# Gate/up phase of the feed-forward layer: step list with weights converted two products ahead, all engines in written order

A Trainium2 kernel in Tile, reviewed for correctness before it was run.

## The reference

~~~python
import jax, jax.numpy as jnp
from jax import lax
import numpy as np
D_MODEL = 1024
BATCH = 1
SEQ = 1024
DEPTH = 1
MLA_HEADS = 8
Q_LORA_RANK = 256
KV_LORA_RANK = 128
QK_NOPE_DIM = 64
QK_ROPE_DIM = 32
V_HEAD_DIM = 64
MLA_SCALE = (QK_NOPE_DIM + QK_ROPE_DIM) ** -0.5
Q_BLOCK = 128
RET_HEADS = 8
RET_HEAD_DIM = 64
RET_CHUNK = 128
D_MIX = MLA_HEADS * V_HEAD_DIM + RET_HEADS * RET_HEAD_DIM
D_FF = 2816
ROPE_THETA = 10000.0
EPS = 1e-6
IN_SIZES = (Q_LORA_RANK, KV_LORA_RANK, QK_ROPE_DIM,
            RET_HEADS * RET_HEAD_DIM, RET_HEADS * RET_HEAD_DIM,
            RET_HEADS * RET_HEAD_DIM, RET_HEADS * RET_HEAD_DIM)
D_IN = sum(IN_SIZES)
SPLIT_POINTS = tuple(int(s) for s in np.cumsum(IN_SIZES)[:-1])
kernel_name = "hybrid_mla_retention_macaron_encoder"
def rms_norm(x, g):
    xf = x.astype(jnp.float32)
    y = xf * lax.rsqrt(jnp.mean(xf * xf, axis=-1, keepdims=True) + EPS)
    return (y * g.astype(jnp.float32)).astype(x.dtype)
def swiglu(x, w_gate, w_up, w_down):
    return (jax.nn.silu(x @ w_gate) * (x @ w_up)) @ w_down
def rope(x, pos_f):
    half = x.shape[-1] // 2
    inv = ROPE_THETA ** (-jnp.arange(half, dtype=jnp.float32) / half)
    ang = pos_f[..., None] * inv
    cos = jnp.cos(ang)[:, :, None, :]
    sin = jnp.sin(ang)[:, :, None, :]
    x1 = x[..., :half].astype(jnp.float32)
    x2 = x[..., half:].astype(jnp.float32)
    return jnp.concatenate([x1 * cos - x2 * sin, x1 * sin + x2 * cos], axis=-1).astype(x.dtype)
def mla_group(c_q, c_kv, k_pe_raw, pos_f, q_norm, w_uq, kv_norm, w_ukv):
    B, S, _ = c_q.shape
    H = MLA_HEADS
    q = (rms_norm(c_q, q_norm) @ w_uq).reshape(B, S, H, QK_NOPE_DIM + QK_ROPE_DIM)
    q_nope = q[..., :QK_NOPE_DIM]
    q_pe = rope(q[..., QK_NOPE_DIM:], pos_f)
    kv = (rms_norm(c_kv, kv_norm) @ w_ukv).reshape(B, S, H, QK_NOPE_DIM + V_HEAD_DIM)
    k_nope = kv[..., :QK_NOPE_DIM]
    v = kv[..., QK_NOPE_DIM:]
    k_pe = rope(k_pe_raw[:, :, None, :], pos_f)[:, :, 0]
    nb = S // Q_BLOCK
    def block(args):
        qn, qp = args
        s = (jnp.einsum('bqhd,bkhd->bhqk', qn, k_nope).astype(jnp.float32)
             + jnp.einsum('bqhr,bkr->bhqk', qp, k_pe).astype(jnp.float32))
        p = jax.nn.softmax(s * MLA_SCALE, axis=-1)
        return jnp.einsum('bhqk,bkhd->bqhd', p.astype(v.dtype), v)
    qn_b = q_nope.reshape(B, nb, Q_BLOCK, H, QK_NOPE_DIM).swapaxes(0, 1)
    qp_b = q_pe.reshape(B, nb, Q_BLOCK, H, QK_ROPE_DIM).swapaxes(0, 1)
    out = lax.map(block, (qn_b, qp_b))
    return out.swapaxes(0, 1).reshape(B, S, H * V_HEAD_DIM)
def retention_scan(q, k, v, log_gamma, inclusive):
    B, S, H, d = q.shape
    C = RET_CHUNK
    nc = S // C
    idx = jnp.arange(C, dtype=jnp.float32)
    rel = idx[:, None] - idx[None, :]
    mask = (rel >= 0) if inclusive else (rel > 0)
    d_inner = jnp.where(mask[None], jnp.exp(log_gamma[:, None, None] * jnp.maximum(rel, 0.0)[None]), 0.0)
    q_dec = jnp.exp(log_gamma[None, :] * (idx[:, None] + 1.0))
    k_dec = jnp.exp(log_gamma[None, :] * (C - 1.0 - idx)[:, None])
    c_dec = jnp.exp(log_gamma * C)
    def to_chunks(t):
        return t.reshape(B, nc, C, H, d).swapaxes(0, 1)
    def step(state, inp):
        qc, kc, vc = inp
        s = jnp.einsum('bihd,bjhd->bhij', qc, kc) * d_inner
        inner = jnp.einsum('bhij,bjhe->bihe', s, vc)
        cross = jnp.einsum('bihd,bhde->bihe', qc * q_dec[None, :, :, None], state)
        state = (state * c_dec[None, :, None, None]
                 + jnp.einsum('bjhd,bjhe->bhde', kc * k_dec[None, :, :, None], vc))
        return state, inner + cross
    state0 = jnp.zeros((B, H, d, d), jnp.float32)
    _, out = lax.scan(step, state0, (to_chunks(q), to_chunks(k), to_chunks(v)))
    return out.swapaxes(0, 1).reshape(B, S, H, d)
def retention_group(r_q, r_k, r_v, r_g, pos_f, decay_fwd, decay_bwd):
    B, S, _ = r_q.shape
    shp = (B, S, RET_HEADS, RET_HEAD_DIM)
    q = rope(r_q.reshape(shp), pos_f).astype(jnp.float32)
    k = rope(r_k.reshape(shp), pos_f).astype(jnp.float32) * (RET_HEAD_DIM ** -0.5)
    v = r_v.reshape(shp).astype(jnp.float32)
    lg_f = jax.nn.log_sigmoid(decay_fwd.astype(jnp.float32))
    lg_b = jax.nn.log_sigmoid(decay_bwd.astype(jnp.float32))
    fwd = retention_scan(q, k, v, lg_f, True)
    bwd = jnp.flip(retention_scan(jnp.flip(q, 1), jnp.flip(k, 1), jnp.flip(v, 1), lg_b, False), 1)
    o = fwd + bwd
    mu = jnp.mean(o, axis=-1, keepdims=True)
    var = jnp.mean(jnp.square(o - mu), axis=-1, keepdims=True)
    o = ((o - mu) * lax.rsqrt(var + EPS)).reshape(B, S, RET_HEADS * RET_HEAD_DIM)
    return (jax.nn.silu(r_g.astype(jnp.float32)) * o).astype(r_q.dtype)
def setup_inputs(seed: int = 0) -> dict:
    key = jax.random.key(seed)
    ks = jax.random.split(key, 24)
    f32 = jnp.float32
    def w(k, shape, fan_in):
        return jax.random.normal(k, shape, f32) * (fan_in ** -0.5)
    def gain(k, shape):
        return 1.0 + 0.02 * jax.random.normal(k, shape, f32)
    L = DEPTH
    offset = jax.random.randint(ks[1], (BATCH, 1), 0, 4096, dtype=jnp.int32)
    positions = offset + jnp.arange(SEQ, dtype=jnp.int32)[None, :]
    decay_init = jnp.asarray(np.log(2.0 ** (5.0 + np.arange(RET_HEADS)) - 1.0), f32)
    return {
        "x": jax.random.normal(ks[0], (BATCH, SEQ, D_MODEL), f32),
        "positions": positions,
        "ffn1_norm": gain(ks[2], (L, D_MODEL)),
        "ffn1_w_gate": w(ks[3], (L, D_MODEL, D_FF), D_MODEL),
        "ffn1_w_up": w(ks[4], (L, D_MODEL, D_FF), D_MODEL),
        "ffn1_w_down": w(ks[5], (L, D_FF, D_MODEL), D_FF),
        "mix_norm": gain(ks[6], (L, D_MODEL)),
        "w_in": w(ks[7], (L, D_MODEL, D_IN), D_MODEL),
        "q_norm": gain(ks[8], (L, Q_LORA_RANK)),
        "w_uq": w(ks[9], (L, Q_LORA_RANK, MLA_HEADS * (QK_NOPE_DIM + QK_ROPE_DIM)), Q_LORA_RANK),
        "kv_norm": gain(ks[10], (L, KV_LORA_RANK)),
        "w_ukv": w(ks[11], (L, KV_LORA_RANK, MLA_HEADS * (QK_NOPE_DIM + V_HEAD_DIM)), KV_LORA_RANK),
        "ret_decay_fwd": decay_init[None, :] + 0.05 * jax.random.normal(ks[12], (L, RET_HEADS), f32),
        "ret_decay_bwd": decay_init[None, :] + 0.05 * jax.random.normal(ks[13], (L, RET_HEADS), f32),
        "w_o": w(ks[14], (L, D_MIX, D_MODEL), D_MIX),
        "ffn2_norm": gain(ks[15], (L, D_MODEL)),
        "ffn2_w_gate": w(ks[16], (L, D_MODEL, D_FF), D_MODEL),
        "ffn2_w_up": w(ks[17], (L, D_MODEL, D_FF), D_MODEL),
        "ffn2_w_down": w(ks[18], (L, D_FF, D_MODEL), D_FF),
        "final_norm": gain(ks[19], (D_MODEL,)),
    }
def reference(x, positions, ffn1_norm, ffn1_w_gate, ffn1_w_up, ffn1_w_down, mix_norm, w_in,
              q_norm, w_uq, kv_norm, w_ukv, ret_decay_fwd, ret_decay_bwd, w_o,
              ffn2_norm, ffn2_w_gate, ffn2_w_up, ffn2_w_down, final_norm):
    pos_f = positions.astype(jnp.float32)
    h = x
    for l in range(DEPTH):
        h = h + 0.5 * swiglu(rms_norm(h, ffn1_norm[l]), ffn1_w_gate[l], ffn1_w_up[l], ffn1_w_down[l])
        n = rms_norm(h, mix_norm[l])
        proj = n @ w_in[l]
        c_q, c_kv, k_pe, r_q, r_k, r_v, r_g = jnp.split(proj, SPLIT_POINTS, axis=-1)
        a = mla_group(c_q, c_kv, k_pe, pos_f, q_norm[l], w_uq[l], kv_norm[l], w_ukv[l])
        r = retention_group(r_q, r_k, r_v, r_g, pos_f, ret_decay_fwd[l], ret_decay_bwd[l])
        h = h + jnp.concatenate([a, r], axis=-1) @ w_o[l]
        h = h + 0.5 * swiglu(rms_norm(h, ffn2_norm[l]), ffn2_w_gate[l], ffn2_w_up[l], ffn2_w_down[l])
    return rms_norm(h, final_norm)
_drawn_inputs = setup_inputs
def setup_inputs(seed=0):
    import zlib
    import numpy as np
    out = dict(_drawn_inputs(seed))
    spreads = {}
    factors = {'ffn1_norm': 5.535,
     'mix_norm': 3.334,
     'q_norm': 8.0,
     'kv_norm': 8.0,
     'ffn2_norm': 7.746,
     'final_norm': 2.835}
    for name, (base, spread) in spreads.items():
        noise = np.random.default_rng([zlib.crc32(name.encode()), seed]).standard_normal(out[name].shape)
        drawn = base * np.exp(spread * noise) if base else spread * noise
        out[name] = __import__('jax').numpy.asarray(drawn.astype(out[name].dtype))
    for name, factor in factors.items():
        out[name] = (out[name] * factor).astype(out[name].dtype)
    return out
~~~

## The kernel before

This version passed the check below.

Parts that the change does not touch are left out, as marked.

~~~python
import math
from contextlib import ExitStack
import numpy as np
import concourse.bass as bass
import concourse.tile as tile
from concourse import mybir
from concourse.bass_utils import run_bass_kernel_spmd
from concourse.masks import make_identity
from concourse._compat import with_exitstack
F32 = mybir.dt.float32
F32R = mybir.dt.float32r
BF16 = mybir.dt.bfloat16
I32 = mybir.dt.int32
AF = mybir.ActivationFunctionType
ALU = mybir.AluOpType
AX = mybir.AxisListType
PSUM = bass.MemoryType.PSUM
P = 128
S = 1024
NT = S // P
D = 1024
ND = D // P
DFF = 2816
NF = DFF // P
HA, HR, HD = 8, 8, 64
QL, KVL, RD = 256, 128, 32
QH = HD + RD
NC0 = QL + KVL + RD
C = 256
NCK = S // C
EPS = 1e-6
SCALE = QH ** -0.5
THETA = 10000.0
NROPE = 32
# ... lines 35 to 43 left out
def gap(pool, kb):
    pool.tile([P, kb * 256], F32, name="gap")
def fill_up(pool, size):
    pool.tile([P, size // 4], F32, name="fill", bufs=1)
class Layer:
    def __init__(self, ctx, tc):
        self.tc, self.nc, self.ctx, self.tctx = tc, tc.nc, ctx, ExitStack()
    def split(self, src, hi, lo, eng=None, scale=1.0):
        nc = self.nc
        eng = eng or nc.vector
        if scale == 1.0:
            nc.scalar.copy(out=hi, in_=src)
        else:
            nc.scalar.activation(out=hi, in_=src, func=AF.Copy, scale=scale)
        if scale == 1.0:
            eng.tensor_tensor(out=lo, in0=src, in1=hi.bitcast(F32), op=ALU.subtract)
        else:
            nc.vector.scalar_tensor_tensor(out=lo, in0=src, scalar=scale, in1=hi.bitcast(F32),
                                     op0=ALU.mult, op1=ALU.subtract)
    def rsqrt(self, pool, ss, mult, k, tag, later=False):
        v = self.nc.vector
        a = pool.tile([P, 4, k], F32, name=tag)
        x, y, t, w = (a[:, i] for i in range(4))
        ops = [
            lambda: v.tensor_scalar(out=x, in0=ss, scalar1=mult, scalar2=EPS,
                                    op0=ALU.mult, op1=ALU.add),
            lambda: v.tensor_scalar(out=t.bitcast(I32), in0=x.bitcast(I32), scalar1=1,
                                    scalar2=None, op0=ALU.logical_shift_right),
            lambda: v.tensor_scalar(out=y.bitcast(I32), in0=t.bitcast(I32), scalar1=-1.0,
                                    scalar2=float(0x5F3759DF), op0=ALU.mult, op1=ALU.add),
            lambda: v.tensor_scalar(out=w, in0=x, scalar1=-0.5, scalar2=None, op0=ALU.mult)]
        for _ in range(3):
            if k == 1:
                ops.append(lambda: v.scalar_tensor_tensor(out=t, in0=y, scalar=y, in1=w,
                                                          op0=ALU.mult, op1=ALU.mult))
            else:
                ops.append(lambda: v.tensor_tensor(out=t, in0=y, in1=y, op=ALU.mult))
                ops.append(lambda: v.tensor_tensor(out=t, in0=t, in1=w, op=ALU.mult))
            ops.append(lambda: v.scalar_tensor_tensor(out=y, in0=t, scalar=1.5, in1=y,
                                                      op0=ALU.add, op1=ALU.mult))
        if later:
# ... lines 85 to 93 left out
    def row_squares(self, pool, t, junk):
        nc = self.nc
        s2 = pool.tile([P, 2], F32, name="s2")
# ... lines 97 to 100 left out
        ss = pool.tile([P, 1], F32, name="ss")
        nc.vector.tensor_tensor(out=ss, in0=s2[:, 0:1], in1=s2[:, 1:2], op=ALU.add)
        return ss
    def norm_parts(self, gbc, alloc, x, early):
# ... lines 105 to 111 left out
        def stats(c, later=False):
            if early:
                junk = [self.ps.tile([P, S], F32, name="mm") for _ in range(2)]
            else:
                xns[c] = alloc()
                junk = [xns[c][:, i] for i in range(2)]
            ss = self.small.tile([P, 2], F32, name="ss2", bufs=4)
# ... lines 119 to 124 left out
        def scale(c, half):
# ... lines 126 to 130 left out
            for i in range(2):
                h, r = self.h[:, 2 * c + i, hs], rs[c][:, i:i + 1]
                if half:
                    nc.gpsimd.tensor_tensor(out=xn[:, i, hs], in0=h, in1=gbc[:, hs], op=ALU.mult)
                    v.tensor_scalar(out=xn[:, i, hs], in0=xn[:, i, hs], scalar1=r, scalar2=None,
                                    op0=ALU.mult)
                else:
                    v.scalar_tensor_tensor(out=xn[:, i, hs], in0=h, scalar=r, in1=gbc[:, hs],
                                           op0=ALU.mult, op1=ALU.mult)
                some(1)
        def turn(c, q):
            ps = self.ps.tile([P, 2, 2, P], F32, name="tp")
# ... lines 143 to 151 left out
    def gain_rows(self, pool, gain):
        gbc = pool.tile([P, D], F32, name="gbc", bufs=1)
        self.nc.sync.dma_start(out=gbc, in_=gain.partition_broadcast(P))
        return gbc
    def x_tiles(self, pool):
        return [pool.tile([P, 2, 2, S], F32R, name=f"x{i}") for i in range(ND // 2)]
# ... lines 158 to 161 left out
    def start(self, x):
        nc, tc = self.nc, self.tc
        keep = self.ctx.enter_context(tc.tile_pool(name="keep", bufs=1))
        fill_up(keep, 480)
        self.small = self.ctx.enter_context(tc.tile_pool(name="small", bufs=2))
        self.ps = self.ctx.enter_context(tc.tile_pool(name="ps", bufs=2, space=PSUM))
        fill_up(self.ctx.enter_context(tc.tile_pool(name="edge", bufs=1, side="right")), 480)
        self.h = self.ctx.enter_context(tc.tile_pool(name="h", bufs=1)).tile([P, NT, D], F32,
                                                                             name="h")
        self.xv = x[0].rearrange("(t p) d -> t p d", p=P)
        dram = self.ctx.enter_context(tc.tile_pool(name="dram", bufs=1,
                                                   space=bass.MemoryType.DRAM))
        self.hid = dram.tile([NF // 2, 7, P, 512], F32, name="hid")
        self.wdt = dram.tile([NF // 2, 4, P, 512], F32, name="wdt")
        self.hres = dram.tile([NT, P, D], F32, name="hres")
        self.load_x(0, 1)
        warm = self.small.tile([P, 1], F32, name="warm", bufs=1)
        nc.vector.memset(warm, 0.0)
        nc.scalar.activation(out=warm, in_=warm, func=AF.Silu)
        self.ident = keep.tile([P, P], F32, name="ident")
        make_identity(nc, self.ident)
    def load_x(self, a, b):
        for t in range(a, b):
            self.nc.sync.dma_start(out=self.h[:, t, :], in_=self.xv[t])
    def ffn(self, gain, wg, wu, wd, first, extra=None):
        nc, tc = self.nc, self.tc
        with ExitStack() as ctx:
            self.gate_up(ctx, gain, wg, wu, wd, first)
        if first:
            self.tabs = self.tctx.enter_context(tc.tile_pool(name="tabs", bufs=1))
            fill_up(self.tabs, 32)
        with ExitStack() as ctx:
            self.down(ctx, wd, first, extra)
    def gate_up(self, ctx, gain, wg, wu, wd, first):
        nc, tc, v = self.nc, self.tc, self.nc.vector
        HF = S // 2
        def open_pool(name, bufs=1, side="left"):
            return ctx.enter_context(tc.tile_pool(name=name, bufs=bufs, side=side,
                                                  reuse_waits="tile"))
        epool = open_pool("early")
        early = epool.tile([P, 4, 512], F32, name="early")
# ... lines 203 to 206 left out
        def fetch(n, f):
            raw = raws[n, f] = rpool.tile([P, D], F32, name="raw")
            w = {"g": wg, "u": wu}[n][0]
            nc.sync.dma_start(out=raw.rearrange("p (t n) -> p t n", n=P),
                              in_=w[:, f * P:(f + 1) * P].rearrange("(t p) n -> p t n", p=P))
        h1, h2 = slice(0, 512), slice(512, 1024)
        def combine(f):
            g, u = raws["g", f], raws["u", f]
            s = {k: spool.tile([P, 512], F32, name="s") for k in (1, 3, 2, 4)}
            tt = nc.gpsimd.tensor_tensor
            tt(out=s[1], in0=u[:, h1], in1=u[:, h2], op=ALU.add)
            tt(out=s[2], in0=s[1], in1=g[:, h1], op=ALU.subtract)
            tt(out=s[3], in0=g[:, h1], in1=u[:, h1], op=ALU.subtract)
            tt(out=s[4], in0=g[:, h2], in1=s[2], op=ALU.subtract)
            sums[f] = s
        def convert(f, k):
            src = (raws["g", f][:, h1] if k == "a11" else raws["g", f][:, h2] if k == "a12" else
                   raws["u", f][:, h2] if k == "a22" else sums[f][k])
            w = wpool.tile([P, 2, 512], F32R, name="gu")
            self.split(src, w[:, 0], w[:, 1])
            wts[f, k] = w
        def product(out, f, a, b, start):
            w, x = wts.pop((f, a)), X[b]
            for dt in range(4):
                l, r = w[:, :, dt * P:(dt + 1) * P], x[:, :, dt]
                for i, (p, q) in enumerate(((0, 0), (0, 1), (1, 0))):
                    nc.tensor.matmul(out, l[:, p], r[:, q], start=start and dt == 0 and i == 0,
                                     stop=dt == 3 and i == 2, skip_group_check=True)
        all_ = slice(0, D)
        room = {"u2": ((4, h1), (6, h1)), "u3": ((5, h1), (7, h1)), "up": ((0, all_), (1, all_)),
                "gate1": ((2, h1), (2, h2)), "gate2": ((3, h1), (3, h2)),
                "p1": ((4, h2), (5, h2)), "s": ((6, h2), (7, h2))}
        turns = {}
        def take(name):
# ... lines 241 to 244 left out
        def p1(f):
            banks[f] = [self.ps.tile([P, HF], F32, name="dn")]
            product(banks[f][0], f, "a11", "11", True)
            kept[f, "p1"] = (early[:, 2 * f] if f < 2 else
                             take("p1"))
            nc.scalar.copy(out=kept[f, "p1"], in_=banks[f][0])
        def p2(f):
            product(banks[f][0], f, "a12", "21", False)
            kept[f, "gate1"] = (early[:, 2 * f + 1] if f < 2 else
                                take("gate1"))
            nc.scalar.activation(out=kept[f, "gate1"], in_=banks[f][0], func=AF.Silu)
        def add(out, ps, other):
            v.tensor_tensor(out=out, in0=ps, in1=other, op=ALU.add)
        def p6(f):
            b = self.ps.tile([P, HF], F32, name="tp")
            product(b, f, 2, "t2", True)
            kept[f, "u2"] = take("u2")
            add(kept[f, "u2"], b, kept[f, "p1"])
        def p7(f):
            mm = self.ps.tile([P, S], F32, name="mm")
            banks[f] += [mm[:, h1], mm[:, h2]]
            product(banks[f][1], f, 3, "t3", True)
            kept[f, "u3"] = take("u3")
            add(kept[f, "u3"], banks[f][1], kept[f, "u2"])
        def p5(f):
            product(banks[f][2], f, 1, "t1", True)
            kept[f, "up"] = take("up")
            add(kept[f, "up"][:, h2], banks[f][2], kept[f, "u3"])
        def p4(f):
            product(banks[f][1], f, "a22", "t4", False)
            up = kept[f, "up"]
            add(up[:, h1], banks[f][1], kept[f, "u2"])
            v.tensor_tensor(out=up[:, h1], in0=up[:, h1], in1=kept[f, "gate1"], op=ALU.mult)
        def p3(f):
            product(banks[f][2], f, 4, "22", False)
            up, g = kept[f, "up"], take("gate2")
            add(g, banks[f][2], kept[f, "u2"])
            nc.scalar.activation(out=g, in_=g, func=AF.Silu)
            v.tensor_tensor(out=up[:, h2], in0=up[:, h2], in1=g, op=ALU.mult)
            kept[f, "hidden"] = up
        def store(f):
            up, m = kept[f, "hidden"], f // 2
            nc.sync.dma_start(out=self.hid[m, f % 2], in_=up[:, h1])
            if f % 2:
                nc.sync.dma_start(out=self.hid[m, 2], in_=up[:, h2])
        def hidden_sums(m):
            e, o = kept.pop((2 * m, "hidden")), kept.pop((2 * m + 1, "hidden"))
            s1, s2 = take("s"), take("s")
            tt = nc.gpsimd.tensor_tensor
            tt(out=s1, in0=e[:, h2], in1=o[:, h2], op=ALU.add)
            tt(out=s2, in0=s1, in1=e[:, h1], op=ALU.subtract)
            tt(out=e[:, h2], in0=e[:, h1], in1=e[:, h2], op=ALU.subtract)
            tt(out=e[:, h1], in0=o[:, h1], in1=s2, op=ALU.subtract)
            return [lambda i=i, s=s: nc.sync.dma_start(out=self.hid[m, i], in_=s)
                    for i, s in ((3, s1), (4, s2), (5, e[:, h2]), (6, e[:, h1]))]
        def fetch_down(m):
            b = kept["down"] = epool.tile([P, 4, 512], F32, name="early")
            for i in range(2):
                nc.sync.dma_start(out=b[:, 2 * i:2 * i + 2].rearrange("p k n -> p (k n)"),
                                  in_=wd[0][(2 * m + i) * P:(2 * m + i + 1) * P])
        def down_sums(m):
            b = kept.pop("down")
            tt = nc.gpsimd.tensor_tensor
            tt(out=b[:, 0], in0=b[:, 1], in1=b[:, 0], op=ALU.subtract)
            tt(out=b[:, 1], in0=b[:, 3], in1=b[:, 1], op=ALU.subtract)
            tt(out=b[:, 3], in0=b[:, 3], in1=b[:, 0], op=ALU.subtract)
            tt(out=b[:, 2], in0=b[:, 2], in1=b[:, 3], op=ALU.subtract)
            return [lambda i=i, j=j: nc.sync.dma_start(out=self.wdt[m, i], in_=b[:, j])
                    for i, j in ((0, 0), (1, 3), (2, 1), (3, 2))]
        pools = {}
        def x_block(k):
            pools[k] = tc.tile_pool(name=f"x{k}", bufs=1, reuse_waits="tile")
            pool = pools[k].__enter__()
            ctx.push(pools[k])
            X[k] = pool.tile([P, 2, 4, HF], F32R, name=f"x{k}")
        for k in ("11", "21", "t2", "t3", "t1", "t4"):
            x_block(k)
        with tc.tile_pool(name="gbc", bufs=2, reuse_waits="tile") as gpool:
            if first:
                self.load_x(1, 4)
            gbc = self.gain_rows(gpool, gain[0])
            fetch("g", 0)
            fetch("u", 0)
            if first:
                self.load_x(4, NT)
            else:
                for t in range(NT):
                    nc.sync.dma_start(out=self.hres[t], in_=self.h[:, t])
            fetch("g", 1)
            rs = {}
            def stats(t0, n):
                ss = gpool.tile([P, n], F32, name=f"ssn{n}", bufs=2)
                for i in range(n):
                    junk = self.ps.tile([P, S], F32, name="mm")
# ... lines 339 to 346 left out
            def turn(k, t, src):
                ps = self.ps.tile([P, 4, P], F32, name="tp")
# ... lines 349 to 351 left out
                self.split(ps, dst[:, 0], dst[:, 1])
            convert(0, "a11")
            convert(0, "a12")
            for c in range(2):
                stats(2 * c, 2)
# ... lines 357 to 359 left out
            for t in range(4):
                turn("21", t, self.h[:, t, h2])
            p1(0)
            combine(0)
            stats(4, 4)
            p2(0)
            convert(1, "a11")
            convert(1, "a12")
            tt = lambda eng, o, a, b: eng.tensor_tensor(out=o, in0=a, in1=b, op=ALU.subtract)
            t2s = {}
            for t in range(4):
                lo, hi = self.h[:, t], self.h[:, t + 4]
                scale(t + 4)
                t2s[t] = gpool.tile([P, 512], F32, name="t2", bufs=4)
                tt(v, lo[:, h1], hi[:, h1], lo[:, h1])
                tt(v, t2s[t], hi[:, h2], lo[:, h1])
                turn("t2", t, t2s[t])
                tt(nc.gpsimd, hi[:, h1], hi[:, h2], hi[:, h1])
                tt(nc.gpsimd, lo[:, h2], lo[:, h2], t2s[t])
            p1(1)
            for k in (2, 3):
                convert(0, k)
            for t in range(4):
                turn("t3", t, self.h[:, t + 4, h1])
            p2(1)
            p6(0)
            for t in range(4):
                turn("t1", t, self.h[:, t, h1])
            p7(0)
            for k in (1, "a22"):
                convert(0, k)
            fetch("u", 1)
            for t in range(4):
                turn("t4", t, self.h[:, t, h2])
            p5(0)
            convert(0, 4)
            combine(1)
        x_block("22")
        for t in range(4):
            turn("22", t, self.h[:, t + 4, h2])
        p4(0)
        p3(0)
        def block(f):
            stores = []
            if f + 1 < NF:
                fetch("g", f + 1)
            store(f - 1)
            if f % 2 == 0:
                stores += hidden_sums(f // 2 - 1)
            if f == 2:
                fetch_down(0)
            if f + 1 < NF:
                fetch("u", f + 1)
            if f > 1:
                convert(f, "a11")
            convert(f, 2)
            if f > 1:
                p1(f)
            convert(f, 3)
            p6(f)
            for g in stores:
                g()
            if f > 1:
                convert(f, "a12")
            stores = down_sums(f // 2 if f % 2 else 0) if f > 1 and (f % 2 or f == 2) else []
            p7(f)
            convert(f, 1)
            if f > 1:
                p2(f)
            convert(f, "a22")
            p5(f)
            for g in stores:
                g()
            if f % 2 == 0:
                fetch_down(f // 2)
            convert(f, 4)
            p4(f)
            if f + 1 < NF:
                combine(f + 1)
            p3(f)
        block(1)
        with tc.manual_schedule(engines={nc.gpsimd.engine, nc.sync.engine}):
            for f in range(2, NF):
                block(f)
            store(NF - 1)
            for g in hidden_sums(NF // 2 - 1):
                g()
    def down(self, ctx, wd, first, extra):
        nc, tc = self.nc, self.tc
        v = nc.vector
        tail = not first
        upool = ctx.enter_context(tc.tile_pool(name="u", bufs=1))
        rpool = ctx.enter_context(tc.tile_pool(name="rawd", bufs=3, reuse_waits="tile"))
        wpool = ctx.enter_context(tc.tile_pool(name="wd", bufs=NF // 2 + 1 if tail else 3,
                                               reuse_waits="tile"))
        res = self.xv if first else self.hres
        HF, NM = 512, NF // 2
        u1, u2, u3 = (upool.tile([P, 4, HF], F32, name=f"u{i}") for i in range(3))
        def quadrant(i, j, t):
            return self.h[:, 4 * i + t, j * HF:(j + 1) * HF]
        def operands(m, a, b):
            raw = rpool.tile([P, 2, HF], F32, name="rawd")
            nc.sync.dma_start(out=raw[:, 0], in_=self.hid[m, a])
            if isinstance(b, int):
                src = self.wdt[m, b - 1]
            else:
                r, c = 2 * m + b[0], b[1] * HF
                src = wd[0][r * P:(r + 1) * P, c:c + HF]
            nc.sync.dma_start(out=raw[:, 1], in_=src)
            w = wpool.tile([P, 2, 2, HF], F32R, name="wd")
            self.split(raw.rearrange("p k n -> p (k n)"), w[:, 0].rearrange("p k n -> p (k n)"),
                       w[:, 1].rearrange("p k n -> p (k n)"))
            return w
        def mm(out, w, t, start, stop):
            ts_ = slice(t * P, (t + 1) * P)
            for i, (p, q) in enumerate(((0, 0), (0, 1), (1, 0))):
                nc.tensor.matmul(out, w[:, p, 0, ts_], w[:, q, 1], start=start and i == 0,
                                 stop=stop and i == 2, skip_group_check=True)
        def half_add(out, ps, other):
            v.scalar_tensor_tensor(out=out, in0=ps, scalar=0.5, in1=other, op0=ALU.mult,
                                   op1=ALU.add)
        def add(i, j, t, u):
            q = quadrant(i, j, t)
            nc.gpsimd.tensor_tensor(out=q, in0=q, in1=u[:, t], op=ALU.add)
        def to_quadrant(i, j):
            return lambda t, ps: half_add(quadrant(i, j, t), ps, quadrant(i, j, t))
        def after1(t, ps):
            nc.scalar.activation(out=u1[:, t], in_=ps, func=AF.Copy, scale=0.5)
# ... lines 488 to 499 left out
        for n, (side, on, a, b, after) in enumerate(passes):
            if not on and side == 0:
                banks[0] = [self.ps.tile([P, HF], F32, name=("dn", "tp")[t % 2]) for t in range(4)]
            elif not on:
                ms = [self.ps.tile([P, S], F32, name="mm") for _ in range(2)]
                banks[1] = [ms[t // 2][:, t % 2 * HF:(t % 2 + 1) * HF] for t in range(4)]
            if tail and n == len(passes) - 1:
                ws = [operands(m, a, b) for m in range(NM)]
                for t in range(4):
# ... lines 509 to 512 left out
            for m in range(NM):
                w = operands(m, a, b)
                for t in range(4):
                    mm(banks[side][t], w, t, not on and m == 0, m == NM - 1)
                if n == 0 and m == 2:
                    for t in range(NT):
                        nc.sync.dma_start(out=self.h[:, t], in_=res[t])
                if n == 1 and m == 2 and extra:
                    with tc.tile_pool(name="tab", bufs=1) as pool:
                        extra(pool.tile([P, 2 * D], F32, name="tab"))
            for t in range(4):
                after(t, banks[side][t])
    def tables(self, buf, positions, dec_f, dec_b):
        nc, v = self.nc, self.nc.vector
        n, H2, at = NROPE, 2 * HR, 0
        def scratch(*shape):
# ... lines 529 to 531 left out
            at += size
            return t if len(shape) == 1 else t.rearrange("p (a b) -> p a b", a=shape[0])
        d, a, z, z2 = (scratch(H2) for _ in range(4))
        nc.sync.dma_start(out=d[:, 0:HR], in_=dec_f[0].partition_broadcast(P))
        nc.sync.dma_start(out=d[:, HR:H2], in_=dec_b[0].partition_broadcast(P))
        v.scalar_tensor_tensor(out=a, in0=d, scalar=-1.0, in1=d, op0=ALU.mult, op1=ALU.max)
        nc.scalar.activation(out=z, in_=a, func=AF.Exp, scale=-1.0)
# ... lines 539 to 547 left out
        lg = self.lg = self.tabs.tile([P, H2], F32, name="lg")
        v.scalar_tensor_tensor(out=lg, in0=a, scalar=-2.0, in1=d, op0=ALU.mult, op1=ALU.add)
        pairs = lg.rearrange("p (s g a) -> p s g a", s=2, a=2)
        self.cdec = self.tabs.tile([P, 2, HR // 2], F32, name="cdec")
# ... lines 552 to 556 left out
        lgr = self.lgr = self.tabs.tile([P, HR], F32, name="lgr")
        v.tensor_copy(out=lgr[f_], in_=lg[f_, 0:HR])
        v.tensor_copy(out=lgr[b_], in_=lg[b_, HR:H2])
        i_, dist = scratch(1), scratch(4)
        nc.gpsimd.iota(i_, pattern=[[0, 1]], base=0, channel_multiplier=1,
                       allow_small_or_imprecise_dtypes=True)
        tab = self.kdec = self.tabs.tile([P, 2, H2], F32, name="kdec")
# ... lines 564 to 576 left out
        at += 1
        nc.sync.dma_start(out=pi_.bitcast(I32), in_=positions[0].rearrange("(t p) -> p t", p=P))
        v.tensor_copy(out=pf, in_=pi_.bitcast(I32))
        for f in range(n):
            nc.gpsimd.memset(inv[:, f:f + 1], float(np.float32(THETA ** (-f / n))))
        nc.gpsimd.memset(hp, math.pi / 2)
        self.cos = self.tabs.tile([P, NT, n], F32, name="cos")
        self.sin = self.tabs.tile([P, NT, n], F32, name="sin")
# ... lines 585 to 602 left out
    def masks(self):
        nc, v, lg = self.nc, self.nc.vector, self.lg
        W = C + P
        dpos, dneg = self.rg[:, 1, 0:W], self.rg[:, 2, 0:W]
        nc.gpsimd.iota(dpos, pattern=[[1, W]], base=-P, channel_multiplier=-1,
                       allow_small_or_imprecise_dtypes=True)
        v.tensor_scalar(out=dneg, in0=dpos, scalar1=-1.0, scalar2=0.0, op0=ALU.mult, op1=ALU.max)
# ... lines 610 to 619 left out
    def rope(self, pool, src, dst, cos, sin, nh, half):
        nc, v = self.nc, self.nc.vector
        a = pool.tile([P, nh, 2, half], F32, name="ropeA")
        b = pool.tile([P, nh, 2, half], F32, name="ropeB")
        s4 = src.rearrange("p h (two f) -> p h two f", two=2)
        d4 = dst.rearrange("p h (two f) -> p h two f", two=2)
        for t, table in ((a, cos), (b, sin)):
            tb = table.unsqueeze(1).unsqueeze(1).broadcast_to([P, nh, 2, half])
            v.tensor_tensor(out=t, in0=s4, in1=tb, op=ALU.mult)
        nc.gpsimd.tensor_tensor(out=d4[:, :, 0], in0=a[:, :, 0], in1=b[:, :, 1], op=ALU.subtract)
        nc.gpsimd.tensor_tensor(out=d4[:, :, 1], in0=a[:, :, 1], in1=b[:, :, 0], op=ALU.add)
    def mix(self, mix_norm, w_in, q_norm, w_uq, kv_norm, w_ukv, w_o):
        nc, tc = self.nc, self.tc
        rctx, kctx, xctx, cctx, mctx = (ExitStack() for _ in range(5))
        def open_pool(name, bufs=1, side="right"):
            return tc.tile_pool(name=name, bufs=bufs, side=side)
        with open_pool("edge2") as edge, open_pool("rg") as rg_pool:
            fill_up(edge, 32)
            self.rg = rg_pool.tile([P, NT, HR * HD], F32, name="rg")
            c_pool = cctx.enter_context(open_pool("c", side="left"))
            self.c = c_pool.tile([P, NT, NC0], F32, name="c")
            ret = self.project(mix_norm, w_in, q_norm, kv_norm, rctx, kctx, xctx)
            with open_pool("ret", 2) as pool:
                with tc.manual_schedule():
                    mla = self.mla_prepare(ret.send(pool), w_uq, w_ukv)
                    next(mla)
# ... lines 646 to 651 left out
            with open_pool("qn") as qn_pool, open_pool("rawo", 4) as raws:
                self.qn = qn_pool.tile([P, NT, HA, QH], F32, name="qn")
                with open_pool("mla") as keep:
                    project_out = self.out_project(raws, keep, rg_pool, w_o)
                    with open_pool("vhl") as vpool:
                        try:
                            mla.send((keep, vpool))
# ... lines 659 to 662 left out
                        next(project_out)
                        with open_pool("atts", 2) as small, open_pool("att", 2) as pool:
                            self.attention(small, pool, project_out)
                    for _ in project_out:
                        pass
    def project(self, mix_norm, w_in, q_norm, kv_norm, rctx, kctx, xctx):
        nc, tc = self.nc, self.tc
        w = w_in[0].rearrange("(t p) n -> p t n", p=P)
        CW = 256
        wctx = ExitStack()
        xpool = xctx.enter_context(tc.tile_pool(name="x", bufs=1, side="right"))
        x = self.x_tiles(xpool)
        with (tc.tile_pool(name="gap", bufs=1) as pg, tc.tile_pool(name="w0", bufs=2) as p0,
              tc.tile_pool(name="xn", bufs=2, side="right") as pn):
            gap(pg, 23)
            w0 = p0.tile([P, 2, ND, NC0], F32R, name="w0", bufs=1)
            for dt in range(0, ND, 2):
                raw = p0.tile([P, 2, NC0], F32, name="raw0")
                nc.sync.dma_start(out=raw, in_=w[:, dt:dt + 2, 0:NC0])
                self.split(raw, w0[:, 0, dt:dt + 2], w0[:, 1, dt:dt + 2])
            gbc = self.gain_rows(p0, mix_norm[0])
            stats, scale, turn = self.norm_parts(
                gbc, lambda: pn.tile([P, 2, D], F32, name="xn"), x, False)
            order = (2, 3, 0, 1)
            def products(t):
                ts_ = slice(t * P, (t + 1) * P)
                o = self.ps.tile([P, 512], F32, name="dn")
# ... lines 690 to 694 left out
            stats(order[1])
            for i, c in enumerate(order):
                scale(c, 0)
                scale(c, 1)
                for q in range(4):
                    turn(c, q)
                if i + 2 < len(order):
                    stats(order[i + 2])
                products(2 * c)
                products(2 * c + 1)
        wpool = wctx.enter_context(tc.tile_pool(name="win", bufs=2, side="right"))
        tiles = {}
        def load(ch, dt):
            raw = wpool.tile([P, 2, CW], F32, name="rawin")
            c0 = NC0 + ch * CW
            nc.sync.dma_start(out=raw, in_=w[:, dt:dt + 2, c0:c0 + CW])
            wts = []
            for i in range(2):
                wts.append(wpool.tile([P, 2, CW], F32R, name="win", bufs=5))
# ... lines 714 to 716 left out
        for ch in range(8):
            if ch % 2 == 0:
                ms = [self.ps.tile([P, S], F32, name="mm") for _ in range(2)]
                os_ = [ms[t // 4][:, (t % 4) * CW:(t % 4 + 1) * CW] for t in range(NT)]
            else:
                ms = [self.ps.tile([P, 512], F32, name=("dn", "tp")[i % 2]) for i in range(4)]
                os_ = [ms[t // 2][:, (t % 2) * CW:(t % 2 + 1) * CW] for t in range(NT)]
            for dt in range(ND):
                if dt % 2 == 0:
                    wt = load(ch, dt)
                if ch == 7 and dt == 6:
                    ret = self.retention(xpool)
                    next(ret)
# ... lines 730 to 738 left out
            if ch == 0:
                self.rq, self.rk, self.mask, self.rv = (
                    ctx.enter_context(tc.tile_pool(name=nm, bufs=1)).tile([P, HR, k], F32, name=nm)
# ... lines 742 to 748 left out
            for t in range(NT):
# ... lines 750 to 754 left out
                elif kind == 2:
                    vv = self.rv[:, t, cs].rearrange("p (h d) -> p h d", h=nh)
                    nc.scalar.copy(out=self.rv[:, t, cs], in_=os_[t])
                    mu = self.small.tile([P, nh], F32, name="mu")
# ... lines 759 to 767 left out
    def retention(self, xpool):
# ... lines 769 to 772 left out
        def carve(name, dtype, *names):
            buf = xpool.tile([P, 4 * S], dtype, name=name, bufs=1)
# ... lines 775 to 788 left out
        def transposes(src, hp, half, ps=None):
            cs = slice(hp * P, (hp + 1) * P)
            if ps is None:
                ps = self.ps.tile([P, 512], F32, name="tp")
# ... lines 793 to 841 left out
        def states(hp, ps=None):
            if ps is None:
                ps = self.ps.tile([P, 512], F32, name="tp")
# ... lines 845 to 874 left out
        def scores(h, half, c):
            k, q = kTs[h // 2, half], qz[half][h % 2]
            if c == 0:
                ps = self.ps.tile([P, S], F32, name="mm")
# ... lines 879 to 885 left out
        def masked(h, half, c):
# ... lines 887 to 889 left out
            sf = take("sw", R2, C) if whole(h) else pool.tile([P, R2, C], F32, name="sf", bufs=2)
# ... lines 891 to 898 left out
        def cross(h, half):
            q = qz[half][h % 2]
            u = us[h, half] = self.ps.tile([P, 512], F32, name="dn")
# ... lines 902 to 930 left out
        def output(h, half):
            ot = units[h, half] = pool.tile([P, 512], F32, name="ot")
# ... lines 933 to 935 left out
        def back(h, half):
            ot = units.pop((h, half))
            ps = self.ps.tile([P, 512], F32, name="tp")
# ... lines 939 to 945 left out
        def square(hp, half):
            sq = sums[hp, half] = pool.tile([P, 4, P], F32, name="sq", bufs=1)
            queues["act"].append((("sq", hp, half), lambda: nc.scalar.activation(
                out=sq, in_=place(self.rq, hp, half), func=AF.Square)))
        def total(hp, half):
            need("act", ("sq", hp, half))
            if half == 0:
                sums[hp] = self.small.tile([P, 2, 4, 2], F32, name="ss16")
# ... lines 954 to 982 left out
        ps = self.ps.tile([P, S], F32, name="mm")
# ... lines 984 to 990 left out
        states(0, self.ps.tile([P, S], F32, name="mm")[:, 0:512])()
# ... lines 992 to 994 left out
        places["shl"].append(pool.tile([P, S], F32R, name="shl", bufs=1))
        places["qdec"].append(pool.tile([P, C], F32, name="qdec", bufs=1))
        qdist = pool.tile([P, C], F32, name="qdist", bufs=1)
# ... lines 998 to 1004 left out
        for i in range(-1, n + 7):
            now, past, old = unit(i), unit(i - 1), unit(i - 2)
            if i == n - 2:
                yield xpool.tile([P, 4 * S], F32, name="x0", bufs=1)
# ... lines 1009 to 1058 left out
    def low_rank_norms(self, pool, q_norm, kv_norm):
# ... lines 1060 to 1064 left out
        s2 = self.small.tile([P, 2, NT], F32, name="ss16")
        for t in range(NT):
            sq = pool.tile([P, QL], F32, name="ropeA")
# ... lines 1068 to 1081 left out
    def mla_prepare(self, raw, w_uq, w_ukv):
        nc, v, c = self.nc, self.nc.vector, self.c
        NQ = HA * QH
# ... lines 1085 to 1091 left out
        def transposes(col, tiles, rows=P):
            ps = self.ps.tile([P, 512], F32, name="tp")
# ... lines 1094 to 1098 left out
        def cq(u):
            ps = transposes(0, [(2 * u + i, j) for i in range(2) for j in range(2)])
            cqTs[u] = qpool.tile([P, 2, 2, 2, P], F32R, name="cqT")
            dst = cqTs[u].rearrange("p s i j n -> p s (i j n)")
            self.split(ps, dst[:, 0], dst[:, 1])
        wv = pool.tile([P, 2, HA * HD], F32R, name="wv", bufs=1)
        wq = qpool.tile([P, 2, 2, NQ], F32R, name="wq", bufs=1)
        again = pool.tile([P, S], F32, name="rawm", bufs=1)
# ... lines 1107 to 1114 left out
        self.ckvT = keep.tile([P, 2, S], F32R, name="ckvT")
        self.wk = keep.tile([P, 2, HA * HD], F32R, name="wk")
        self.kT = [keep.tile([P, 2, S], F32R, name=f"kT{i}") for i in range(2)]
        self.vhl = vpool.tile([P, NT, HA, 2, HD], F32R, name="vhl")
# ... lines 1119 to 1127 left out
        def queries(t):
            cqT = cqTs[t // 2]
            q_ps = self.ps.tile([P, S], F32, name="mm")[:, 32:32 + NQ]
# ... lines 1131 to 1139 left out
        def values(t):
            ts_ = slice(t * P, (t + 1) * P)
            v_ps = self.ps.tile([P, 512], F32, name="dn")
# ... lines 1143 to 1160 left out
    def attention(self, small, pool, after):
# ... lines 1162 to 1170 left out
        def keys(hp):
            tmp = pool.tile([P, S], F32, name="k2", bufs=1)
            second[hp] = tmp
            for half in range(2):
                hs = slice(half * 512, (half + 1) * 512)
                ps = self.ps.tile([P, 512], F32, name="dn")
# ... lines 1177 to 1182 left out
        def queries(h, halves=(0, 1)):
            if halves[0] == 0:
                qTs[h] = pool.tile([P, 2, S], F32R, name="qTa")
            qT = qTs[h]
            for half in halves:
                ps = self.ps.tile([P, 512], F32, name="tp")
# ... lines 1189 to 1194 left out
        def scores(h, t):
            kT, qT = self.kT[h % 2], qTs[h]
            ts_ = slice(t * P, (t + 1) * P)
            ps = self.ps.tile([P, S], F32, name="mm")
# ... lines 1199 to 1202 left out
            mx = small.tile([P, 1], F32, name="mx", bufs=4)
            v.tensor_reduce(out=mx, in_=ps, axis=AX.X, op=ALU.min)
            pr = pool.tile([P, S], F32, name="pr")
            if t % 2 == 0:
                sums[h, t // 2] = small.tile([P, 2], F32, name="sum", bufs=6)
# ... lines 1208 to 1210 left out
        def flip(h, t):
            pr = pts.pop((h, t))
            if t % 2 == 0:
                pts[h, "T", t // 2] = pool.tile([P, 2, NT, 2 * P], F32R, name="pT")
            pT = pts[h, "T", t // 2]
            for half in range(2):
                ps = self.ps.tile([P, 512], F32, name="tp")
# ... lines 1218 to 1224 left out
        def values(h, u):
            pT = pts.pop((h, "T", u))
            ps = self.ps.tile([P, 512], F32, name="dn")
# ... lines 1228 to 1233 left out
            ot = small.tile([P, 2 * P], F32, name="ota")
            nc.scalar.copy(out=ot, in_=o)
            pts[h, "O", u] = ot
        def finish(h, u):
            ot = pts.pop((h, "O", u))
            ps = self.ps.tile([P, 512], F32, name="dn")
            for j in range(2):
                nc.tensor.transpose(ps[:, j * P:(j + 1) * P], ot[:, j * P:(j + 1) * P], self.ident)
            on = small.tile([P, 2, HD], F32, name="ona")
            v.tensor_reduce(out=on, in_=ps[:, 0:2 * P].rearrange("p (j s e) -> p j e s", j=2, s=2),
                            axis=AX.X, op=ALU.add)
            ri = small.tile([P, 2], F32, name="ri", bufs=6)
# ... lines 1246 to 1271 left out
    def out_project(self, raws, keep, rg_pool, w_o):
        nc, tc, v = self.nc, self.tc, self.nc.vector
        w = w_o[0].rearrange("(t p) n -> p t n", p=P)
        CW = 256
        NCH = D // CW
        mixed = self.qn.rearrange("p t (g a) d -> p t g (a d)", a=2)
        def fetch(ch):
            out = []
            for dt in range(0, ND, 2):
                out.append(raws.tile([P, 2, CW], F32, name="rawo"))
                nc.sync.dma_start(out=out[-1], in_=w[:, dt:dt + 2, ch * CW:(ch + 1) * CW])
            return out
        def weights(ch):
            if ch % 2:
                t = rg_pool.tile([P, 2, ND, CW], F32R, name="rg")
                return t[:, 0], t[:, 1]
            return [keep.tile([P, ND, CW], F32R, name=nm) for nm in ("ckvT", "kT0")]
# ... lines 1289 to 1296 left out
        ms = [keep.tile([P, 2, ND, P], F32R, name="kT1")]
        def transposes(t):
            for half in (1, 0):
                ps = self.ps.tile([P, 512], F32, name="tp")
# ... lines 1301 to 1308 left out
        with ExitStack() as ctx:
            ms += [ctx.enter_context(tc.tile_pool(name=f"m{t}", bufs=1)).tile(
                [P, 2, ND, P], F32R, name=f"m{t}") for t in range(1, NT)]
            transposes(1)
            for ch in range(NCH):
                if ch + 1 < NCH:
                    raw = fetch(ch + 1)
                for t in range(NT):
                    o = self.ps.tile([P, 512], F32, name="dn")
# ... lines 1318 to 1329 left out
    def final(self, gain, out):
        nc, tc = self.nc, self.tc
        ov = out[0].rearrange("(t p) d -> t p d", p=P)
        with tc.tile_pool(name="fin", bufs=4, side="right") as pool:
            gbc = self.gain_rows(pool, gain)
            for t in (4, 5, 6, 7, 0, 1, 2, 3):
                xn = pool.tile([P, D], F32, name="fo")
# ... lines 1337 to 1363 left out
_INS = ["x", "positions", "ffn1_norm", "ffn1_w_gate", "ffn1_w_up", "ffn1_w_down", "mix_norm",
        "w_in", "q_norm", "w_uq", "kv_norm", "w_ukv", "ret_decay_fwd", "ret_decay_bwd", "w_o",
        "ffn2_norm", "ffn2_w_gate", "ffn2_w_up", "ffn2_w_down", "final_norm"]
def kernel(**inputs):
# ... lines 1368 to 1370 left out
    for name in _INS:
        a = np.ascontiguousarray(inputs[name])
        arrays[f"in_{name}"] = a
        args.append(nc.dram_tensor(f"in_{name}", a.shape, mybir.dt.from_np(a.dtype),
                                   kind="ExternalInput").ap())
    args.append(nc.dram_tensor("out_0", (1, S, D), F32, kind="ExternalOutput").ap())
# ... lines 1377 to 1381 left out
~~~

## The change

The per-block body of the Winograd-style gate/up product is flattened into one list of steps, seven products per column block, in the order p1, p6, p7, p2, p5, p4, p3. Each step converts the weights of the product two steps later before it issues its own matmuls, so TensorE should always have a ready operand. The last gating multiply of a block is deferred into the next step so that it does not hold up VectorE. The loop now fixes the order of every engine, not only GpSimd and Sync.

~~~diff
--- before.py
+++ after.py
@@ -279,10 +279,10 @@
             product(banks[f][2], f, 4, "22", False)
             up, g = kept[f, "up"], take("gate2")
             add(g, banks[f][2], kept[f, "u2"])
             nc.scalar.activation(out=g, in_=g, func=AF.Silu)
-            v.tensor_tensor(out=up[:, h2], in0=up[:, h2], in1=g, op=ALU.mult)
             kept[f, "hidden"] = up
+            return [lambda: v.tensor_tensor(out=up[:, h2], in0=up[:, h2], in1=g, op=ALU.mult)]
         def store(f):
             up, m = kept[f, "hidden"], f // 2
             nc.sync.dma_start(out=self.hid[m, f % 2], in_=up[:, h1])
             if f % 2:
@@ -397,54 +397,66 @@
         x_block("22")
         for t in range(4):
             turn("22", t, self.h[:, t + 4, h2])
         p4(0)
-        p3(0)
-        def block(f):
-            stores = []
-            if f + 1 < NF:
-                fetch("g", f + 1)
-            store(f - 1)
-            if f % 2 == 0:
-                stores += hidden_sums(f // 2 - 1)
-            if f == 2:
-                fetch_down(0)
-            if f + 1 < NF:
-                fetch("u", f + 1)
-            if f > 1:
-                convert(f, "a11")
-            convert(f, 2)
-            if f > 1:
-                p1(f)
-            convert(f, 3)
-            p6(f)
-            for g in stores:
-                g()
-            if f > 1:
-                convert(f, "a12")
-            stores = down_sums(f // 2 if f % 2 else 0) if f > 1 and (f % 2 or f == 2) else []
-            p7(f)
-            convert(f, 1)
-            if f > 1:
-                p2(f)
-            convert(f, "a22")
-            p5(f)
-            for g in stores:
-                g()
-            if f % 2 == 0:
-                fetch_down(f // 2)
-            convert(f, 4)
-            p4(f)
-            if f + 1 < NF:
-                combine(f + 1)
-            p3(f)
-        block(1)
-        with tc.manual_schedule(engines={nc.gpsimd.engine, nc.sync.engine}):
-            for f in range(2, NF):
-                block(f)
-            store(NF - 1)
-            for g in hidden_sums(NF // 2 - 1):
-                g()
+        p3(0)[0]()
+        fetch("g", 2)
+        store(0)
+        convert(1, 2)
+        fetch("u", 2)
+        convert(1, 3)
+        p6(1)
+        p7(1)
+        convert(1, 1)
+        convert(1, "a22")
+        p5(1)
+        convert(1, 4)
+        p4(1)
+        combine(2)
+        p3(1)[0]()
+        steps = [(g, f, k) for f in range(2, NF) for g, k in (
+            (p1, "a11"), (p6, 2), (p7, 3), (p2, "a12"), (p5, 1), (p4, "a22"), (p3, 4))]
+        with tc.manual_schedule():
+            late, stores = [], []
+            for n in (0, 1):
+                convert(*steps[n][1:])
+            for n, (g, f, k) in enumerate(steps):
+                if g is p1:
+                    if f + 1 < NF:
+                        fetch("g", f + 1)
+                if n + 2 < len(steps):
+                    convert(*steps[n + 2][1:])
+                for c in late:
+                    c()
+                if g is p1:
+                    store(f - 1)
+                late = g(f) or []
+                if g is p6:
+                    if f + 1 < NF:
+                        fetch("u", f + 1)
+                    if f == 2:
+                        fetch_down(0)
+                    stores = hidden_sums(f // 2 - 1) if f % 2 == 0 else []
+                    if f % 2 and f > 3:
+                        stores = down_sums(f // 2)
+                elif g is p2:
+                    for c in stores:
+                        c()
+                    if f % 2 == 0 and f > 2:
+                        fetch_down(f // 2)
+                elif g is p7:
+                    if f + 1 < NF:
+                        combine(f + 1)
+                elif g is p4 and f in (2, 3):
+                    for c in down_sums(f - 2):
+                        c()
+                    if f == 2:
+                        fetch_down(1)
+        for c in late:
+            c()
+        store(NF - 1)
+        for c in hidden_sums(NF // 2 - 1):
+            c()
     def down(self, ctx, wd, first, extra):
         nc, tc = self.nc, self.tc
         v = nc.vector
         tail = not first
~~~

## The check

The check is the build for the chip, then a run in the instruction-level simulator with its race detector on. The run must end, and the outputs must be finite and agree with the reference within bounds. The ways it can end:

A. it passes
B. a data race: two accesses to the same memory (SBUF, PSUM or DRAM) that nothing orders, a PSUM bank conflict among them
C. a semaphore race: a wait that different increments can meet, or an increment or clear that is not ordered with a wait and can change what the wait sees
D. deadlock or hang: instructions wait on each other for ever, whether the build finds the cycle, the simulator stops, or the run times out
E. NaN or inf turns up in an output or on the way
F. wrong values: finite, but they differ from the reference by more than the check allows
G. a read of memory that was never written or still holds another tile's data, or an access out of bounds
H. the build refuses the kernel: no space, an operand or instruction that the hardware rules do not allow, or a check of the builder such as low-precision accumulation
I. the chip stops the program with an error

## The review, before the run

The greatest risk is a slot cycle. The old block fixed only GpSimd and Sync; `with tc.manual_schedule():` also fixes TensorE, ScalarE and VectorE. Data dependencies point backwards in written order, so only a tile that waits for a later-written release can close a cycle. Some buffer counts are not shown, so small counts are tried as well.

**Weights `gu`.** Step n converts step n+2, then multiplies step n, so three tiles are live (n, n+1, n+2). With three buffers, `convert(*steps[n + 2][1:])` waits for product n-1, written earlier. With two it would wait for product n, which needs nothing from ScalarE or VectorE behind that conversion.

**Raw weights.** `fetch("g", f+1)` comes at p1(f), with g(f), u(f) and g(f+1) live. `fetch("u", f+1)` comes after p6(f). The last read of g(f), `convert(f,"a12")`, is written at the start of that step, so three buffers suffice.

**Sums `s`, the least trusted place.** `combine(f + 1)` moved up to p7(f). By then conversions 2, 3 and 1 of f are written, but `convert(f,4)` comes only at the p5 step. With four buffers, GpSimd stalls on the new `s[4]` until that conversion. The work ahead of it (the a22 conversion and p2) needs nothing from GpSimd behind the combine, so the stall ends.

**`early`, one buffer.** Its first user ends at p4(1). After that the order is fetch_down(0) at p6(2), down_sums(0) and its stores at p4(2), fetch_down(1), down_sums(1) at p4(3), fetch_down(2) at p2(4), down_sums(2) from p6(5). Each fetch follows the preceding stores. The last pair is fetch_down(10) at f=20 and down_sums(10) at f=21, so m = 0..10 are each done once.

**PSUM.** `mm` takes four banks, `tp` two and `dn` two. Per block, `dn` lives from p1 to p2, `tp` through p6 and `mm` from p7 to p3, one allocation each. Moving p2 behind p6 and p7 puts no other start into its bank, since p1(f+1) comes later and uses the other buffer. The pairs p1/p2, p7/p4 and p5/p3 keep their order and start flags, so the sums are unchanged. The hardware allows a mid-group read once synchronised, by the Trainium skill's PSUM page, and the two halves of `mm` are separate banks.

**Rooms in `h`.**
- `up` alternates tiles 0 and 1. up(2) is first written at p5(2), after the four stores of hidden_sums(0), which are issued at p2(2) and still read tile 0. Every even f repeats this.
- The `p1` room is read at p6, `gate1` at p4, `u3` at p5 and `u2` last at p3, each within its own block and before its place returns.
- The two `s` places are rewritten only after the previous pair's stores.

**Deferred multiply.** p3 returns a closure over its local `up` and `g`. It runs in the p1(f+1) step before `store(f - 1)`, which there stores the block just gated. hidden_sums follows at p6. p3(0) and p3(1) call it at once, and the last one runs after the loop before `store(NF - 1)`. The next `gate2` uses the other half of tile 3.

**Step indices.** The order a11, 2, 3, a12, 1, a22, 4 matches the keys popped by p1, p6, p7, p2, p5, p4, p3. At p4(f) the lookahead is (f+1, a11), fetched at p1(f). At p3(f) it is (f+1, 2), whose sums were written at p7(f). The lookahead is bounded at the end. store(0..21) occur once each, and hidden_sums(0..9) in the loop plus 10 after it.

**Block 1.** The unrolled sequence matches the former `block(1)`.

**After the loop.** The last stores leave the manual section. `hid` and `h` dependencies still order them against `down`.

**Build.** No shape, dtype or allocation size changes, and every operation existed before.

The remaining doubt is the hidden buffer counts and how strictly the manual section takes slots.

A 0.86, B 0.02, C 0.01, D 0.07, E 0.005, F 0.015, G 0.01, H 0.01, I 0.00

Forecast: A

## The result

The version passed the check.

## An earlier try

An earlier version of this change produced NaN or inf:

~~~text
NonfiniteError: hid_75 has 65536 nan elements, 100%
~~~

From that version to this one:

~~~diff
--- before.py
+++ after.py
@@ -394,18 +394,19 @@
             p5(0)
             convert(0, 4)
             combine(1)
         x_block("22")
         for t in range(4):
             turn("22", t, self.h[:, t + 4, h2])
         p4(0)
         p3(0)[0]()
         fetch("g", 2)
+        store(0)
         convert(1, 2)
         fetch("u", 2)
         convert(1, 3)
         p6(1)
         p7(1)
         convert(1, 1)
         convert(1, "a22")
         p5(1)
         convert(1, 4)
@@ -416,23 +417,24 @@
             (p1, "a11"), (p6, 2), (p7, 3), (p2, "a12"), (p5, 1), (p4, "a22"), (p3, 4))]
         with tc.manual_schedule():
             late, stores = [], []
             for n in (0, 1):
                 convert(*steps[n][1:])
             for n, (g, f, k) in enumerate(steps):
                 if g is p1:
                     if f + 1 < NF:
                         fetch("g", f + 1)
-                    store(f - 1)
                 if n + 2 < len(steps):
                     convert(*steps[n + 2][1:])
                 for c in late:
                     c()
+                if g is p1:
+                    store(f - 1)
                 late = g(f) or []
                 if g is p6:
                     if f + 1 < NF:
                         fetch("u", f + 1)
                     if f == 2:
                         fetch_down(0)
                     stores = hidden_sums(f // 2 - 1) if f % 2 == 0 else []
                     if f % 2 and f > 3:
                         stores = down_sums(f // 2)
~~~

## Which parts matter

Each of these was run through the same check:

- the change without its part at lines 401 to 446 (from `p3(0)`) of the kernel before: gave wrong values ("output 0 (1, 1024, 1024): relative error 1.011e+00 (under 2e-2 is asked for); farthest at (0, 517, 109): 14.09975814819336 for -4.1057257652282715")

## Why

Two places where this change can go wrong are the completeness of the writes to `hid` and the gating of what they store. The earlier try fails at the first, the run with a part left out at the second.

**Completeness of `hid`.** `store(f)` writes slab `hid[m, f % 2]`, and for odd f also `hid[m, 2]`. `hidden_sums(m)` writes slabs 3 to 6. Only `store(0)` writes `hid[0, 0]`.
- In the loop, `store(f - 1)` runs for f = 2 to 21, which covers stores 1 to 20. `store(NF - 1)` covers 21. Store 0 has to come from the unrolled preamble, where `store(0)` now follows `fetch("g", 2)`.
- The earlier try lacked that line. Its message counts 65536 NaN elements, which is 128 × 512, exactly one slab. The simulator fills unwritten memory with NaN, so the unwritten `hid[0, 0]` fits the message. The pass list in `down` that would name the reading trip is left out.

**Order of gate and store.** `p3` no longer multiplies `up[:, h2]` by the gate. It returns a closure that becomes `late`. In the next step `for c in late:` comes before `if g is p1: store(f - 1)`, so the store is traced after the multiply and Tile orders the read behind the write.
- The earlier try had the store first. From the code, for f = 4, 6, ..., 20 it stores blocks 3, 5, ..., 19, so `hid[1, 2]` to `hid[9, 2]` would have held ungated values. Block 1 was safe because `p3(1)[0]()` multiplies at once, and block 21 because its store follows the final `late`.
- Tile would then order the multiply after the store's read. Such values would be finite, with no race to report. This slip was not run alone; the NaN stopped that try.
- The run with the old block code kept shows the same kind of error. There `p3(f)` is called and its closure is dropped, so no second half is gated. The outputs were finite with a relative error of 1.011.

**Readers after the multiply.** `hidden_sums` reads both `up` tiles and overwrites both halves of the even block's tile. In the loop it is called at p6 of even f, after `late` and `store(f - 1)` in the p1 step; the last call follows the final `late` and `store(NF - 1)`. `kept.pop` there also needs the stores to have looked up their tiles first.

**Products and PSUM.** The product order p1, p6, p7, p2, p5, p4, p3 is that of the old block. The continuing products p2, p4 and p3 follow p1, p7 and p5 in the same bank, and only the first of each pair sets `start`. By the Trainium skill's PSUM page a start clears the written-bits of its own bank, not the data, and the two halves of `mm` are separate banks.

**Slots under `manual_schedule()`.** `convert(*steps[n + 2][1:])` holds three `gu` tiles live. `combine(f + 1)` after p7 precedes `convert(f, 4)`, which is written at the p5 step. If `s` has four buffers, the last write waits for that conversion, which needs nothing from GpSimd behind the combine. Had that conversion been placed behind ScalarE or VectorE work that needs the new sums, a cycle could have closed. That was not run.

**`early`.** Its pool keeps the default `bufs=1`. `fetch_down(0)` follows p4(1), the last reader of the first tile. Each later fetch follows the preceding `down_sums` stores in code order.

**Not settled.** The pools for `raw`, `s` and `gu` are in left-out lines, so their margin is unknown. The two corrections were only run together, so no run shows what each does alone.

## On a chip

The pass shows order and values but not whether converting two products ahead keeps TensorE busy; the Trainium skill's overview says to profile on hardware and judge by MFU and LDWEIGHTS busy share. No run on a chip is shown.

## The review in hindsight

The forecast was right. Two of its steps cover the faults of the earlier try: "It runs in the p1(f+1) step before `store(f - 1)`" and "store(0..21) occur once each". These are exactly the two things the earlier try had wrong, and both were checked by order and by count rather than assumed.

Three small statements do not quite match the code, without effect on the result. "The unrolled sequence matches the former `block(1)`" holds except that `fetch("u", 2)` now follows `convert(1, 2)` instead of preceding it. "Moving p2 behind p6 and p7" describes no move: the old block already ran p7 before p2. "the four stores of hidden_sums(0), which are issued at p2(2) and still read tile 0" is too wide: only the stores of `e[:, h2]` and `e[:, h1]` read the `up` tile of block 0; the other two read `s1` and `s2`, taken from the `s` room.

The 0.07 given to a deadlock rested on hidden buffer counts, which was a fair place for doubt.

## What to carry to other kernels

When a loop body is flattened or its first trips are unrolled, list every index of each output slab and find its one write; in the earlier try the store of block 0 was missing, and the message of one whole slab of NaN fits that. When an operation is deferred through a closure, check that every caller runs it and that every reader of its output is written after that call. Tile orders accesses as they are written, so a reader placed before an in-place update gets the old value, which can be finite and wrong with no race to report; the run with the dropped closures, where the update never ran, failed with finite wrong values.
